# A change to a kernel

A Trainium2 kernel in Tile for eight cores. Each change is traced through the code before it is run; then its result is given, and at the end why.

## The inputs

From the reference program:

~~~python
D_MODEL = 1024
BATCH = 1
SEQ = 1024
DEPTH = 1
D_FF = 2816
MACARON_WEIGHT = 0.5
NORM_EPS = 1e-6
GLA_HEADS = 4
GLA_DK = 64
GLA_DV = 128
GLA_GATE_RANK = 16
GLA_GATE_NORMALIZER = 16.0
GLA_CHUNK = 64
RWKV_HEADS = 8
RWKV_N = 64
RWKV_DECAY_RANK = 64
RWKV_AAA_RANK = 64
RWKV_GATE_RANK = 128
RWKV_GN_EPS = 64e-5
GLA_WIDTH = GLA_HEADS * GLA_DV
RWKV_WIDTH = RWKV_HEADS * RWKV_N
MIX_WIDTH = GLA_WIDTH + RWKV_WIDTH
GLA_COLS = (GLA_HEADS * GLA_DK, GLA_HEADS * GLA_DK, GLA_WIDTH, GLA_WIDTH, GLA_GATE_RANK)
RWKV_COLS = (RWKV_WIDTH, RWKV_WIDTH, RWKV_WIDTH, RWKV_DECAY_RANK, RWKV_AAA_RANK, RWKV_GATE_RANK)
GLA_PROJ = 2 * GLA_HEADS * GLA_DK + 2 * GLA_WIDTH + GLA_GATE_RANK
RWKV_PROJ = 3 * RWKV_WIDTH + RWKV_DECAY_RANK + RWKV_AAA_RANK + RWKV_GATE_RANK
PROJ_WIDTH = GLA_PROJ + RWKV_PROJ
kernel_name = "hybrid_gla_rwkv7_macaron_block"
_first_inputs = setup_float32
~~~

The reference program's inputs, by name, type and shape, before any split over the cores:

~~~text
x: bfloat16 [1, 1024, 1024]
ffn1_norm: bfloat16 [1, 1024]
ffn1_w_gate: bfloat16 [1, 1024, 2816]
ffn1_w_up: bfloat16 [1, 1024, 2816]
ffn1_w_down: bfloat16 [1, 2816, 1024]
mix_norm: bfloat16 [1, 1024]
w_in: bfloat16 [1, 1024, 3344]
gla_alpha_w2: bfloat16 [1, 16, 256]
gla_alpha_b: bfloat16 [1, 256]
gla_norm: bfloat16 [1, 128]
rwkv_mu: bfloat16 [1, 1792]
rwkv_w0: bfloat16 [1, 512]
rwkv_w2: bfloat16 [1, 64, 512]
rwkv_a0: bfloat16 [1, 512]
rwkv_a2: bfloat16 [1, 64, 512]
rwkv_g2: bfloat16 [1, 128, 512]
rwkv_k_k: bfloat16 [1, 512]
rwkv_k_a: bfloat16 [1, 512]
rwkv_r_k: bfloat16 [1, 8, 64]
rwkv_ln_w: bfloat16 [1, 512]
rwkv_ln_b: bfloat16 [1, 512]
w_out: bfloat16 [1, 1024, 1024]
ffn2_norm: bfloat16 [1, 1024]
ffn2_w_gate: bfloat16 [1, 1024, 2816]
ffn2_w_up: bfloat16 [1, 1024, 2816]
ffn2_w_down: bfloat16 [1, 2816, 1024]
final_norm: bfloat16 [1024]
~~~

## The kernel

This version passes the check below. Parts that the changes do not touch are left out, as marked.

~~~python
import numpy as np
import ml_dtypes
import concourse.bass as bass
from concourse import mybir
from concourse.kernels.custom_comms import mesh
A = mybir.AluOpType
F = mybir.ActivationFunctionType
bf = mybir.dt.bfloat16
f32 = mybir.dt.float32
GROUPS = [list(range(8))]
D = 1024
FF = 352
MT = [(0, 128), (128, 128), (256, 96)]
GP = 1552
WIN0 = 17408
LN2_64 = 44.3614195558365
def input_shard_spec():
    ax = ("core_a", "core_b", "hbm")
    spec = {}
    for n in ("ffn1", "ffn2"):
        spec[n + "_w_gate"] = (None, None, ax)
        spec[n + "_w_up"] = (None, None, ax)
        spec[n + "_w_down"] = (None, ax, None)
    return spec
# ... lines 25 to 37 left out
        def low(a, b):
            return ((a // (2 * s)) == (b // (2 * s))) & ((a // s) % 2 == 1) & ((b // s) % 2 == 0)
# ... lines 40 to 50 left out
def kernel(tc, ins, outs):
    nc = tc.nc
    V, S, P, T = nc.vector, nc.scalar, nc.gpsimd, nc.tensor
# ... lines 54 to 56 left out
    CE = 256
    ctab = nc.inline_tensor(cnp[:, :CE].copy(), name="ctab")
    ctab2 = nc.inline_tensor(cnp[:, CE:].copy(), name="ctab2")
    x = ins["x"][0]
    out = outs[0][0]
    with tc.sbuf_pool(name="per", bufs=1) as per, \
         tc.sbuf_pool(name="tmp", bufs=1) as tmp, \
         tc.sbuf_pool(name="dbl", bufs=2) as dbl, \
         tc.sbuf_pool(name="b4", bufs=8) as b4, \
         tc.sbuf_pool(name="wpool", bufs=1) as wpool, \
         tc.psum_pool(name="pff", bufs=2) as pff, \
         tc.psum_pool(name="pmx", bufs=4) as pmx:
        def bank(dt=f32, w=512):
            t = pmx.tile([128, w], dt, name="mxbank")
            return t
        def big(shape, dt=bf):
            t = b4.tile(shape, dt, name="big4")
            return t
        cst = per.tile([128, CE], bf, name="cst")
        cst2 = per.tile([128, cnp.shape[1] - CE], bf, name="cst2")
        nc.sync.dma_start(out=cst[:], in_=ctab[:])
        def C(n):
            o, w = coff[n]
            return cst[:, o:o + w] if o < CE else cst2[:, o - CE:o - CE + w]
        ident = C("ident")
        own = tmp.tile([128, D], bf, name="nxg")
        for h in range(2):
            nc.sync.dma_start(out=own[h * 64:(h + 1) * 64, :],
                              in_=x.rearrange("(h r p) c -> h r p c", h=2, r=8)[h, bass.ds(pid, 1), :, :].squeeze(0))
        prow0 = per.tile([8, 128], bf, name="prow0")
        nc.scalar.dma_start(out=prow0[:], in_=ins["ffn1_norm"][:].flatten().rearrange("(a b) -> a b", b=128))
        xlr = tmp.tile([16, D], bf, name="act")
        nc.scalar.dma_start(out=xlr[:], in_=x.rearrange("(r p) c -> r p c", p=64)[:, 63, :])
        W = {}
        def after(tile, ap):
            P.tensor_copy(tile, ap)
        def load_ffn(n, base, gate=None):
            for wi, w in enumerate(("gate", "up")):
                tl = wpool.tile([128, 8, FF], bf, name=n + w, offset=base + wi * 5632)
                nc.sync.dma_start(out=tl[:], in_=ins["%s_w_%s" % (n, w)][0].rearrange("(a p) c -> p a c", p=128))
                W[n + w] = tl
            load_down(n, base) if gate is None else None
        def load_down(n, base, gate=None):
            tl = wpool.tile([128, 3, D], bf, name=n + "down", offset=base + 11264)
            if gate is not None:
                after(tl[:, 0, 0:1], gate)
            wd = ins[n + "_w_down"][0]
            nc.sync.dma_start(out=tl[:, 0:2, :], in_=wd[0:256, :].rearrange("(a p) c -> p a c", p=128))
            nc.sync.dma_start(out=tl[0:96, 2, :], in_=wd[256:352, :])
            W[n + "down"] = tl
        load_ffn("ffn1", 0, True)
        prow = per.tile([128, 128], bf, name="prow")
        poff, o = {}, 0
        for n, k in (("mix_norm", 8), ("ffn2_norm", 8), ("final_norm", 8),
                     ("gla_alpha_b", 2), ("gla_norm", 1), ("rwkv_mu", 14), ("rwkv_w0", 4),
                     ("rwkv_a0", 4), ("rwkv_k_k", 4), ("rwkv_k_a", 4), ("rwkv_r_k", 4),
                     ("rwkv_ln_w", 4), ("rwkv_ln_b", 4)):
            ap = ins[n]
            src = ap[:] if len(ap.shape) == 1 else ap[:].flatten()
            nc.scalar.dma_start(out=prow[o:o + k, :], in_=src.rearrange("(a b) -> a b", b=128))
            poff[n] = (o, k)
            o += k
        NP = o
        win_d = ins["w_in"][0].rearrange("(a p) c -> p a c", p=128)
        win = []
        WCOLS = ((GP + 1536, GP + 1792), (GP + 512, GP + 1024), (GP, GP + 512), (GP + 1024, GP + 1536),
                 (1536, 1552), (0, 512), (512, 1024), (1024, 1536))
        def load_win(i0, i1, gate):
            wo = WIN0 + sum((c1 - c0) * 16 for c0, c1 in WCOLS[:i0])
            for c0, c1 in WCOLS[i0:i1]:
                t = wpool.tile([128, 8, c1 - c0], bf, name="win%d" % c0, offset=wo)
                wo += (c1 - c0) * 16
                after(t[:, 0, 0:1], gate)
                nc.sync.dma_start(out=t[:], in_=win_d[:, :, c0:c1])
                win.append((c0, c1, t))
        def wcol(k, c0, cw):
            for a, b, t in win:
                if a <= c0 and c0 + cw <= b:
                    return t[:, k, c0 - a:c0 - a + cw]
            raise AssertionError((c0, cw))
        lw = per.tile([128, 512], bf, name="lw")
        g2 = per.tile([128, 512], bf, name="g2")
        aw2 = per.tile([16, 256], bf, name="aw2")
        def load_small():
            nc.sync.dma_start(out=cst2[:], in_=ctab2[:])
            nc.sync.dma_start(out=lw[0:64, :], in_=ins["rwkv_w2"][0])
            nc.sync.dma_start(out=lw[64:128, :], in_=ins["rwkv_a2"][0])
            nc.sync.dma_start(out=g2[:], in_=ins["rwkv_g2"][0])
            nc.sync.dma_start(out=aw2[:], in_=ins["gla_alpha_w2"][0])
        kc = per.tile([128, 8], f32, name="kc")
        for i, v in enumerate((1e-6, 2.0 ** -64, -LN2_64, 64e-5, 0.5 * np.log(65536.0))):
            V.memset(kc[:, i:i + 1], float(v))
        EPS, T64, M64, GEPS, HLN = [kc[:, i:i + 1] for i in range(5)]
        prm0 = per.tile([128, 8], f32, name="prm0")
        prm = per.tile([128, NP], f32, name="prm")
        def PV(n, i):
            o, k = poff[n]
            return prm[:, o + i:o + i + 1]
        def PB(n, w, o0=0, k=None):
            if n == "ffn1_norm":
                return prm0[:].unsqueeze(2).to_broadcast([128, 8, w])
            o, kk = poff[n]
            k = k or kk
            return prm[:, o + o0:o + o0 + k].unsqueeze(2).to_broadcast([128, k, w])
        shist = per.tile([128, 9, 4, 64], bf, name="shist")
        ghist = per.tile([128, 9, 2, 128], bf, name="ghist")
        xl = per.tile([128, 17, 8], bf, name="xl")
        last = per.tile([128, 8], bf, name="last")
        P.memset(xl[:, 0:1, :], 0.0)
        P.memset(last[:], 0.0)
        P.memset(shist[:, 0], 0.0)
        P.memset(ghist[:, 0], 0.0)
        def comm(o, i, stream, **kw):
            mesh.tile_mesh_einops_device(tc, o, i, replica_groups=GROUPS, stream=stream, **kw)
        def rstd_t(xt, gain, dst, n):
            sq = tmp.tile([128, 8, n], bf, name="nsq")
            xg = tmp.tile([128, 8, n], f32, name="nxg")
            S.activation(sq[:], xt, F.Square)
            V.tensor_tensor(out=xg[:], in0=xt, in1=PB(gain, n), op=A.mult)
            ps = bank()
            for d in range(8):
                T.matmul(ps[:, 0:n], lhsT=C("ones"), rhs=sq[:, d, :], start=d == 0, stop=d == 7)
            ln = tmp.tile([128, n], f32, name="nln")
            S.activation(ln[:], ps[:, 0:n], F.Ln, scale=1.0 / D, bias=EPS)
            S.activation(ln[:], ln[:], F.Exp, scale=-0.5)
            V.tensor_tensor(out=dst, in0=xg[:], in1=ln[:].unsqueeze(1).to_broadcast([128, 8, n]), op=A.mult)
        xT = [per.tile([128, 8, 65], bf, name="xT%d" % h) for h in range(2)]
        x1T = [per.tile([128, 8, 65], f32, name="x1T%d" % h) for h in range(2)]
        hall = {}
        def gather(nm, h, src):
            for q in range(2):
                t = big([128, 8, 256])
                comm(t[:], src[:, q * 4:q * 4 + 4, :].rearrange("p d t -> p (d t)"), "g%d%d" % (h, q), repeat="R p f -> S p R f")
                hall[nm, h, q] = t
        def hrhs(nm, h):
            def f(k):
                return hall[nm, h, k // 4][:].rearrange("p r (d t) -> p r d t", d=4)[:, :, k % 4, :]
            return f
        def start():
            pt = bank(bf, 1024)
            T.transpose(pt[:, 0:8], prow0[:], ident[0:8, 0:8])
            V.tensor_copy(prm0[:], pt[:, 0:8])
            pt = bank(bf, 1024)
# ... lines 200 to 204 left out
            for h in range(2):
                h1 = dbl.tile([128, 8, 64], bf, name="h2")
                rstd_t(xT[h][:, :, 1:65], "ffn1_norm", h1[:], 64)
                gather("f1", h, h1)
        def start2():
            pt = bank(bf, 1024)
            for d in range(8):
                T.transpose(pt[:, d * 16:(d + 1) * 16], xlr[:, d * 128:(d + 1) * 128], ident[0:16, 0:16])
            V.tensor_copy(xl[:, 1:17, :], pt[:, 0:128].rearrange("p (d r) -> p r d", d=8))
            for h in range(2):
                V.tensor_copy(xT[h][:, :, 0:1], xl[:, 8 * h:8 * h + 9, :][:, bass.ds(pid, 1), :].rearrange("p a d -> p d a"))
            pt = bank(bf, 1024)
            T.transpose(pt[:, 0:NP], prow[0:NP, :], ident[0:NP, 0:NP])
            V.tensor_copy(prm[:], pt[:, 0:NP])
        def ffn(n, rhs, h, w):
            act = tmp.tile([128, 3, 512], bf, name="act")
            for m, (m0, mw) in enumerate(MT):
                pg = pff.tile([128, 512], f32, name="pg")
                pu = pff.tile([128, 512], f32, name="pu")
                e = dbl.tile([128, 512], f32, name="ffe")
                for ps, wn in ((pg, "gate"), (pu, "up")):
                    for k in range(8):
                        T.matmul(ps[:mw, :], lhsT=W[n + wn][:, k, m0:m0 + mw], rhs=rhs(k), start=k == 0, stop=k == 7)
                        if k == 3:
                            yield 1.05, 0.0
                    if wn == "gate":
                        V.tensor_scalar(out=e[:mw], in0=pg[:mw, :], scalar1=-60.0, scalar2=None, op0=A.max)
                        S.activation(e[:mw], e[:mw], F.Exp, scale=-1.0)
                        S.activation(e[:mw], e[:mw], F.Ln, scale=2.0 ** -64, bias=T64[:mw])
                        S.activation(e[:mw], e[:mw], F.Exp, scale=-1.0, bias=M64[:mw])
                        V.tensor_tensor(out=e[:mw], in0=pg[:mw, :], in1=e[:mw], op=A.mult)
                    else:
                        V.tensor_tensor(out=act[:mw, m, :], in0=pu[:mw, :], in1=e[:mw], op=A.mult)
                    yield 1.05, (1.8 if m == 2 and wn == "up" else 0.0)
            recv = []
            for q in range(2):
                send = big([128, 8, 4, w])
                for dd in range(4):
                    d = q * 4 + dd
                    pd = pff.tile([128, 512], f32, name="pg" if d % 2 == 0 else "pu")
                    for m, (m0, mw) in enumerate(MT):
                        T.matmul(pd[:], lhsT=W[n + "down"][:mw, m, d * 128:(d + 1) * 128], rhs=act[:mw, m, :],
                                 start=m == 0, stop=m == 2)
                    dst = send[:, :, dd, w - 64:]
                    src = pd[:].rearrange("p (s t) -> p s t", s=8)
                    if d % 2 == 0:
                        S.copy(dst, src)
                    else:
                        V.tensor_copy(dst, src)
                    if dd != 3:
                        yield 0.8, 0.0
# ... lines 256 to 266 left out
        def fold(recv, base, dst, w):
            for q in range(2):
                ps = bank()
                for r in range(8):
                    T.matmul(ps[:, 0:4 * w], lhsT=ident, rhs=recv[q][:, r, :], start=r == 0, stop=r == 7)
                V.scalar_tensor_tensor(out=dst[:, q * 4:q * 4 + 4, :], in0=ps[:, 0:4 * w].rearrange("p (d t) -> p d t", d=4),
                                       scalar=0.5, in1=base[:, q * 4:q * 4 + 4, :], op0=A.mult, op1=A.add)
        def ffn1(h):
            recv = yield from ffn("ffn1", hrhs("f1", h), h, 65)
            if h == 0:
                load_win(4, 8, recv[1][:, 0, 0:1])
            fold(recv, xT[h], x1T[h], 65)
            yield 2.1, 1.5
        HV = (slice(0, 64), slice(64, 128))
        def pair(ps, n=4):
            return ps[:, 0:n * 64].rearrange("p (a b) -> p a b", a=n)
        def mm8(ps, lhs, rhs, o=0, start=True, stop=True, n=4):
            for u in range(n):
                for p in HV:
                    T.matmul(ps[p, o + u * 64:o + (u + 1) * 64], lhsT=lhs[p, u, :], rhs=rhs[p, u, :], start=start, stop=stop)
            return ps
        def tr8(ps, src, o=0, n=4):
            for u in range(n):
                for p in HV:
                    T.transpose(ps[p, o + u * 64:o + (u + 1) * 64], src[p, u, :], ident[p, p])
        def bmask(nm, n=4):
            return C(nm).unsqueeze(1).to_broadcast([128, n, 64])
        def f4(nm, dt=f32, pool=tmp):
            return pool.tile([128, 4, 64], dt, name=nm)
        def pj(hm, dst, c0, cw, shift):
            for k in range(8):
                T.matmul(dst, lhsT=wcol(k, c0, cw), rhs=hm[:, k, (0 if shift else 1):65], start=k == 0, stop=k == 7)
        def sigmoid(t, sp=slice(None)):
            S.activation(t, t, F.Exp, scale=-1.0)
            S.activation(t, t, F.Ln, scale=2.0 ** -64, bias=T64[sp])
            S.activation(t, t, F.Exp, scale=-1.0, bias=M64[sp])
        hms, mixTs, done = {}, {}, set()
        def mixer(h):
            hm = hms[h]
            mixT = mixTs[h] = dbl.tile([128, 8, 64], bf, name="mixT")
            pm = tmp.tile([128, 14, 64], f32, name="pm")
            def group(j0, n):
                ps = bank()
                for j in range(n):
                    pj(hm, ps[:, j * 65:(j + 1) * 65], GP + (j0 + j) * 128, 128, True)
                pr = dbl.tile([128, n, 65], f32, name="pr")
                dl = dbl.tile([128, n, 64], f32, name="dl")
                S.copy(pr[:], ps[:, 0:n * 65].rearrange("p (a b) -> p a b", a=n))
                V.tensor_tensor(out=dl[:], in0=pr[:, :, 0:64], in1=pr[:, :, 1:65], op=A.subtract)
                V.tensor_tensor(out=dl[:], in0=dl[:], in1=PB("rwkv_mu", 64, j0, n), op=A.mult)
                V.tensor_tensor(out=pm[:, j0:j0 + n], in0=dl[:], in1=pr[:, :, 1:65], op=A.add)
            r_, k_, v_ = pm[:, 0:4], pm[:, 4:8], pm[:, 8:12]
            group(12, 2)
            lr = tmp.tile([128, 2, 64], f32, name="lr")
            lrb = tmp.tile([128, 2, 64], bf, name="lrb")
            V.tensor_scalar(out=lr[:, 0], in0=pm[:, 12], scalar1=2.0, scalar2=-60.0, op0=A.mult, op1=A.max)
            V.tensor_scalar(out=lr[:, 1], in0=pm[:, 13], scalar1=-60.0, scalar2=None, op0=A.max)
            sigmoid(lr[:])
            V.tensor_scalar(out=lrb[0:64, 0, :], in0=lr[0:64, 0, :], scalar1=2.0, scalar2=-1.0, op0=A.mult, op1=A.add)
            V.tensor_copy(lrb[64:128, 0, :], pm[64:128, 12, :])
            V.tensor_copy(lrb[:, 1, :], lr[:, 1, :])
            yield 0.6, 0.0
            group(4, 4)
            kk = f4("kk")
            sq = f4("kksq", bf)
            V.tensor_tensor(out=kk[:], in0=k_, in1=PB("rwkv_k_k", 64), op=A.mult)
            S.activation(sq[:], kk[:], F.Square)
            yield 1.2, 1.6
# ... lines 335 to 339 left out
            sg = tmp.tile([128, 2, 4, 64], f32, name="sg")
            for w, nm in enumerate(("rwkv_w0", "rwkv_a0")):
                V.tensor_tensor(out=sg[:, w], in0=pair(pz2[w]), in1=PB(nm, 64), op=A.add)
                V.tensor_scalar(out=sg[:, w], in0=sg[:, w], scalar1=-60.0, scalar2=None, op0=A.max)
                sigmoid(sg[:, w])
# ... lines 345 to 348 left out
            S.activation(inv[:], inv[:], F.Ln, scale=65536.0)
            S.activation(inv[:], inv[:], F.Exp, scale=-0.5, bias=HLN)
            V.tensor_tensor(out=kk[:], in0=kk[:], in1=inv[:], op=A.mult)
            cd = float(np.exp(-0.5))
            cs = tmp.tile([128, 2, 4, 64], f32, name="cs")
            V.tensor_tensor_scan(out=cs[:, 0].rearrange("p a b -> p (a b)"), data0=C("reset"),
                                 data1=sg[:, 0].rearrange("p a b -> p (a b)"), initial=0.0, op0=A.mult, op1=A.add)
            V.tensor_tensor(out=cs[:, 1], in0=cs[:, 0], in1=sg[:, 0], op=A.subtract)
            ew = tmp.tile([128, 2, 4, 64], f32, name="ew")
            en = f4("en")
            S.activation(en[:], cs[:, 0], F.Exp, scale=cd)
            S.activation(ew[:], cs[:], F.Exp, scale=-cd)
            a_ = sg[:, 1]
            at, bt, kt = f4("at", bf), f4("bt", bf), f4("kt", bf)
            rt = f4("rt", bf, dbl)
            bb = f4("bb")
            V.tensor_tensor(out=bb[:], in0=kk[:], in1=a_, op=A.mult)
            V.tensor_tensor(out=bb[:], in0=bb[:], in1=en[:], op=A.mult)
            S.copy(bt[:], bb[:])
            V.scalar_tensor_tensor(out=at[:], in0=kk[:], scalar=-1.0, in1=ew[:, 1], op0=A.mult, op1=A.mult)
            yield 0.4, 0.0
            group(0, 4)
            yield 1.2, 0.0
            group(8, 4)
            vb = f4("vb", bf)
            S.copy(vb[:], v_)
            if h == 1:
                load_ffn("ffn2", WIN0)
                done.add("ffn2w")
            yield 1.2, 3.0
            aabT, aab, aakT = f4("aabT", bf), f4("aab", bf), f4("aakT", bf)
            ps = mm8(bank(), bt, at)
            V.tensor_tensor(out=aabT[:], in0=pair(ps), in1=bmask("su"), op=A.mult)
            ps = mm8(bank(), at, bt)
            V.tensor_tensor(out=aab[:], in0=pair(ps), in1=bmask("sl"), op=A.mult)
            Tm, Tt = f4("Tm0", bf), f4("Tt0", bf)
            V.tensor_tensor(out=Tm[:], in0=aab[:], in1=bmask("lv1"), op=A.mult)
            V.tensor_tensor(out=Tm[:], in0=Tm[:], in1=bmask("id"), op=A.add)
            V.tensor_tensor(out=Tt[:], in0=aabT[:], in1=bmask("lv1t"), op=A.mult)
            V.tensor_tensor(out=Tt[:], in0=Tt[:], in1=bmask("id"), op=A.add)
            yield 0.4, 1.6
            ka, kp = f4("ka"), f4("inv")
            wcb = ew[:, 0, :, 63:64].to_broadcast([128, 4, 64])
            bw, kw = f4("bw", bf), f4("kw", bf)
            dgw = f4("en")
            vc = f4("vc", bf)
            tk = dbl.tile([128, 3, 4, 64], bf, name="tk")
            vtk, bwt, kwt = tk[:, 0], tk[:, 1], tk[:, 2]
            xg = tmp.tile([128, 4, 2, 64], bf, name="xg")
            arT = dbl.tile([128, 2, 4, 64], bf, name="arT")
            gate = f4("gate", f32, dbl)
            off = f4("off", f32, dbl)
            def side0():
                V.scalar_tensor_tensor(out=ka[:], in0=a_, scalar=-1.0, in1=PB("rwkv_k_a", 64), op0=A.add, op1=A.mult)
                V.scalar_tensor_tensor(out=ka[:], in0=ka[:], scalar=1.0, in1=k_, op0=A.add, op1=A.mult)
                V.tensor_tensor(out=kp[:], in0=ka[:], in1=en[:], op=A.mult)
                S.copy(kt[:], kp[:])
                P.tensor_tensor(out=bw[:], in0=bb[:], in1=wcb, op=A.mult)
                P.tensor_tensor(out=kw[:], in0=kp[:], in1=wcb, op=A.mult)
                P.tensor_tensor(out=dgw[:], in0=bmask("id"), in1=wcb, op=A.mult)
                ps = bank()
                T.matmul(ps[:, 0:256], lhsT=C("bdones"), rhs=vb[:].rearrange("p a b -> p (a b)"), start=True, stop=True)
                V.scalar_tensor_tensor(out=vc[:], in0=pair(ps), scalar=-1.0 / 64, in1=v_, op0=A.mult, op1=A.add)
            def side1():
                ps = mm8(bank(), kt, at)
                V.tensor_tensor(out=aakT[:], in0=pair(ps), in1=bmask("su"), op=A.mult)
                p1 = bank(bf, 1024)
                tr8(p1, vc, 0)
                tr8(p1, at, 256)
                S.copy(vtk.rearrange("p a b -> p (a b)"), p1[:, 0:256])
                S.copy(xg[:, :, 0, :], p1[:, 256:512].rearrange("p (a b) -> p a b", a=4))
            def side2():
                ps = mm8(bank(), aakT, vtk)
                S.copy(xg[:, :, 1, :], pair(ps))
                p1 = bank(bf, 1024)
                tr8(p1, bw, 0)
                tr8(p1, kw, 256)
                S.copy(tk[:, 1:3].rearrange("p c a b -> p (c a b)"), p1[:, 0:512])
                P.tensor_tensor(out=rt[:], in0=r_, in1=ew[:, 0], op=A.mult)
            def side3():
                ps = bank()
                mm8(ps, bt, rt, 0)
                mm8(ps, kt, rt, 256)
                V.tensor_tensor(out=arT[:].rearrange("p a b c -> p (a b) c"), in0=pair(ps, 8), in1=bmask("ui", 8), op=A.mult)
            def side4():
                pg2 = bank()
                for u in range(4):
                    T.matmul(pg2[:, u * 64:(u + 1) * 64], lhsT=g2[:, u * 128:(u + 1) * 128], rhs=lrb[:, 1, :], start=True, stop=True)
                S.copy(gate[:], pair(pg2))
                rk = f4("kksq", bf)
                P.tensor_tensor(out=ka[:], in0=ka[:], in1=PB("rwkv_r_k", 64), op=A.mult)
                P.tensor_tensor(out=rk[:], in0=ka[:], in1=r_, op=A.mult)
                pbn = bank()
                T.matmul(pbn[:, 0:256], lhsT=C("bdones"), rhs=rk[:].rearrange("p a b -> p (a b)"), start=True, stop=True)
                V.tensor_tensor(out=off[:], in0=pair(pbn), in1=v_, op=A.mult)
                P.tensor_tensor(out=off[:], in0=off[:], in1=PB("rwkv_ln_b", 64), op=A.add)
                P.tensor_tensor(out=off[:], in0=off[:], in1=gate[:], op=A.mult)
                P.tensor_tensor(out=gate[:], in0=gate[:], in1=PB("rwkv_ln_w", 64), op=A.mult)
            sides = [(side0, 0.2), (side1, 0.6), (side2, 0.6), (side3, 0.4), (side4, 0.4)]
            def seed(X):
                ps = bank()
                T.matmul(ps[:, 0:256], lhsT=ident, rhs=X, start=True, stop=False)
                return ps
            def add8(ps, lhs, rhs):
                for u in range(4):
                    for p in HV:
                        T.matmul(ps[p, u * 64:(u + 1) * 64], lhsT=lhs[p, u, :], rhs=rhs[p, u, :], start=False, stop=u == 3)
            def flat(t):
                return t.rearrange("p a b -> p (a b)")
            for li, s in enumerate((2, 4, 8, 16, 32)):
                Z = f4("Z", bf)
                ps = mm8(bank(), aabT, Tm)
                V.tensor_tensor(out=Z[:], in0=pair(ps), in1=bmask("lv%d" % s), op=A.mult)
                psM = seed(flat(Tm[:])) if s != 32 else None
                psT = seed(flat(Tt[:]))
                sides[li][0]()
                yield 0.6 + sides[li][1], 0.2
                if s != 32:
                    add8(psM, Tt, Z)
                    Tm = f4("Tm%d" % ((li + 1) % 2), bf)
                    S.copy(Tm[:], pair(psM))
                add8(psT, Z, Tt)
                Tt = f4("Tt%d" % ((li + 1) % 2), bf)
                V.tensor_copy(Tt[:], pair(psT))
                yield 0.4, 0.6
            gh = dbl.tile([128, 4, 2, 64], bf, name="gh")
            ps = bank()
            for u in range(4):
                for p in HV:
                    T.matmul(ps[p, u * 128:(u + 1) * 128], lhsT=Tt[p, u, :], rhs=xg[p, u].rearrange("p a b -> p (a b)"),
                             start=True, stop=True)
            S.copy(gh[:, 0:2].rearrange("p a b c -> p (a b c)"), ps[:, 0:256])
            V.tensor_copy(gh[:, 2:4].rearrange("p a b c -> p (a b c)"), ps[:, 256:512])
            yield 0.4, 0.7
            G, H = gh[:, :, 0, :], gh[:, :, 1, :]
            rsend = tmp.tile([128, 2, 4, 64], bf, name="rsend")
            ps = mm8(bank(), G, bwt)
            V.tensor_tensor(out=rsend[:, 0], in0=pair(ps), in1=dgw[:], op=A.add)
            ps = bank()
            for u in range(4):
                for p in HV:
                    o = ps[p, u * 64:(u + 1) * 64]
                    T.matmul(o, lhsT=bwt[p, u, :], rhs=H[p, u, :], start=True, stop=False)
                    T.matmul(o, lhsT=kwt[p, u, :], rhs=vtk[p, u, :], start=False, stop=True)
            S.copy(rsend[:, 1], pair(ps))
            if h == 0:
                rrecv = tmp.tile([128, 8, 2, 4, 64], bf, name="rrecv")
            else:
                rrecv = wpool.tile([128, 8, 2, 4, 64], bf, name="rrecv1", offset=WIN0 + 17408)
            comm(rrecv[:].rearrange("p r a b c -> p r (a b c)"), rsend[:].rearrange("p a b c -> p (a b c)"), "s%d" % h,
                 repeat="R p f -> S p R f")
            ps = mm8(bank(), G, arT[:, 0])
            qT = f4("qT", bf, dbl)
            V.tensor_tensor(out=qT[:], in0=pair(ps), in1=rt[:], op=A.add)
            ps = bank()
            for u in range(4):
                for p in HV:
                    o = ps[p, u * 64:(u + 1) * 64]
                    T.matmul(o, lhsT=vtk[p, u, :], rhs=arT[p, 1, u, :], start=True, stop=False)
                    T.matmul(o, lhsT=H[p, u, :], rhs=arT[p, 0, u, :], start=False, stop=True)
            yi = f4("yi", f32, dbl)
            S.copy(yi[:], pair(ps))
            yield 1.0, 4.5
            if h == 1:
                while "chain" not in done:
                    yield 0.0, 0.5
                V.tensor_copy(shist[:, 0], shist[:, 8])
            sh = shist
            nst = 8 if h == 0 else 7
            c0 = 0
            if h == 0:
                V.tensor_copy(sh[:, 1], rrecv[:, 0, 1])
                c0 = 1
            ps = seed(flat(rrecv[:, c0, 1]))
            for c in range(c0, nst):
                nx = seed(flat(rrecv[:, c + 1, 1])) if c + 1 < nst else None
# ... lines 525 to 548 left out
        def gla(h):
# ... lines 550 to 552 left out
            alr = tmp.tile([16, 64], bf, name="alr")
# ... lines 554 to 564 left out
            zb = tmp.tile([128, 2, 64], f32, name="zb")
            V.tensor_tensor(out=zb[:], in0=pair(pz, 2), in1=PB("gla_alpha_b", 64), op=A.add)
            az = tmp.tile([128, 2, 64], f32, name="az")
# ... lines 568 to 571 left out
            ex = tmp.tile([128, 4, 2, 64], f32, name="cs")
# ... lines 573 to 582 left out
            qt = tmp.tile([128, 2, 64], bf, name="gqt")
            qh = dbl.tile([128, 2, 64], bf, name="gqh")
            gk = tmp.tile([128, 2, 64], bf, name="gk")
            gkh = tmp.tile([128, 2, 64], bf, name="gkh")
# ... lines 587 to 590 left out
            gsend = tmp.tile([128, 260], bf, name="gsend")
# ... lines 592 to 602 left out
            vst = dbl.tile([128, 2, 128], bf, name="vst")
# ... lines 604 to 608 left out
            go = dbl.tile([128, 256], f32, name="go")
            gl = tmp.tile([128, 256], f32, name="gl")
            V.tensor_scalar(out=go[:], in0=pgo[:, 0:256], scalar1=-60.0, scalar2=None, op0=A.max)
            V.tensor_scalar(out=gl[:], in0=pgo[:, 0:256], scalar1=PV("gla_norm", 0), scalar2=None, op0=A.mult)
            sigmoid(go[:])
            P.tensor_tensor(out=go[:], in0=gl[:], in1=go[:], op=A.mult)
# ... lines 615 to 617 left out
            ght = tmp.tile([128, 2, 64], bf, name="ght")
            V.tensor_copy(ght[:], pt[:, 0:128].rearrange("p (a b) -> p a b", a=2))
            psc = mm8(bank(), gk, qt, n=2)
            sct = dbl.tile([128, 2, 64], bf, name="sct")
            V.tensor_tensor(out=sct[:], in0=pair(psc, 2), in1=bmask("ui", 2), op=A.mult)
            yield 0.2, 0.5
            pb = bank()
            for j in range(2):
                for p in HV:
                    T.matmul(pb[p, j * 128:(j + 1) * 128], lhsT=ght[p, j, :], rhs=vst[p, j, :], start=True, stop=True)
            S.copy(gsend[:, 0:256], pb[:, 0:256])
            if h == 0:
                grecv = tmp.tile([128, 8, 260], bf, name="grecv")
            else:
                grecv = wpool.tile([128, 8, 260], bf, name="grecv1", offset=WIN0 + 17408 + 8192)
            comm(grecv[:], gsend[:], "t%d" % h, repeat="R p f -> S p R f")
            yield 0.2, 6.0
            if h == 1:
                while "gchain" not in done:
                    yield 0.0, 0.5
                V.tensor_copy(ghist[:, 0], ghist[:, 8])
            gdc = tmp.tile([128, 8, 2], f32, name="gdc")
            V.tensor_tensor(out=gdc[:], in0=grecv[:, :, 256:258], in1=grecv[:, :, 258:260], op=A.add)
            for c in range(8 if h == 0 else 7):
                for j in range(2):
                    V.scalar_tensor_tensor(out=ghist[:, c + 1, j], in0=ghist[:, c, j], scalar=gdc[:, c, j:j + 1],
                                           in1=grecv[:, c, j * 128:(j + 1) * 128], op0=A.mult, op1=A.add)
                yield 0.0, 0.6
            done.add("gchain")
            sz = tmp.tile([128, 2, 128], bf, name="s0")
            V.tensor_copy(sz[:], ghist[:, bass.ds(pid, 1), :, :].squeeze(1))
            yield 0.0, 0.5
            po = [bank(), bank()]
# ... lines 651 to 655 left out
            osq = tmp.tile([128, 256], bf, name="yb")
# ... lines 657 to 664 left out
            ors = tmp.tile([128, 256], f32, name="gl")
            S.activation(ors[:], ps[:, 0:256], F.Ln, scale=1.0 / 128, bias=EPS)
            S.activation(ors[:], ors[:], F.Exp, scale=-0.5)
            P.tensor_tensor(out=mixT[:, 0:4, :].rearrange("p a b -> p (a b)"), in0=go[:], in1=ors[:], op=A.mult)
            done.add("gla%d" % h)
            yield 0.2, 1.5
        def mix_out(h):
            mixT = mixTs[h]
            while "gla%d" % h not in done:
                yield 0.0, 0.5
            ps = bank()
            for d in range(8):
                for k in range(8):
                    T.matmul(ps[:, d * 64:(d + 1) * 64], lhsT=W["out"][:, k, d * 128:(d + 1) * 128], rhs=mixT[:, k, :],
                             start=k == 0, stop=k == 7)
            x2 = x1T[h][:, :, 1:65]
            V.tensor_tensor(out=x2, in0=ps[:].rearrange("p (d t) -> p d t", d=8), in1=x2, op=A.add)
            yield 2.0, 1.3
            h2 = dbl.tile([128, 8, 64], bf, name="h2")
            rstd_t(x2, "ffn2_norm", h2[:], 64)
            gather("f2", h, h2)
            yield 0.3, 6.0
        def ffn2(h):
# ... lines 688 to 691 left out
            yo = dbl.tile([128, 8, 64], bf, name="h2")
# ... lines 693 to 697 left out
            ys = tmp.tile([64, D], bf, name="ew")
# ... lines 699 to 701 left out
            for q in range(4):
                yall = big([64, 8, 256])
                comm(yall[:], ys[:, q * 256:(q + 1) * 256], "g%d%d" % (h, q % 2), repeat="R p f -> S p R f")
                nc.sync.dma_start(out=ov[:, :, q * 256:(q + 1) * 256], in_=yall[:])
            yield 0.5, 0.0
        tasks = []
        def spawn(prio, gen, at):
            tasks.append([prio, gen, at])
        clock = [0.0]
        def step(t, msg=None):
            try:
                cost, lat = t[1].send(msg)
            except StopIteration:
                tasks.remove(t)
                return
            clock[0] += cost
            t[2] = clock[0] + lat
        def half(h):
            me = yield
            me[0] = 0 if h == 0 else 4
            yield from ffn1(h)
            if h == 1:
                done.add("ffn1")
            me[0] = 1 if h == 0 else 3
            hm = hms[h] = dbl.tile([128, 8, 65], bf, name="hm")
            rstd_t(x1T[h][:], "mix_norm", hm[:], 65)
            yield 0.3, 1.8
            g = mixer(h)
            first = next(g)
            spawn(2 if h == 0 else 3.5, gla(h), clock[0] + 3.0)
            yield first
            yield from g
            if h == 0:
                while "ffn1" not in done:
                    yield 0.0, 0.5
                W["out"] = wpool.tile([128, 8, D], bf, name="wout", offset=0)
                nc.sync.dma_start(out=W["out"][:], in_=ins["w_out"][0].rearrange("(a p) c -> p a c", p=128))
            yield from mix_out(h)
            me[0] = 5 if h == 0 else 6
            while "ffn2w" not in done:
                yield 0.0, 0.5
            yield from ffn2(h)
        start()
        load_down("ffn1", 0, hall["f1", 0, 1][:, 0, 0:1])
        load_small()
        load_win(0, 4, hall["f1", 0, 1][:, 0, 0:1])
        start2()
        for h in range(2):
            g = half(h)
            next(g)
            tasks.append([0, g, 0.0])
        with tc.manual_schedule(engines={mybir.EngineType.PE}):
            for t in list(tasks):
                step(t, t)
            while tasks:
                t = min(tasks, key=lambda t: (max(t[2], clock[0]), t[0]))
                clock[0] = max(clock[0], t[2])
                step(t)
~~~

## The check

Each version is built for the chip and then run in the instruction-level simulator with its race detector on. The run must end, and the outputs must be finite and agree with the reference within bounds. A version can fail by a data race, a semaphore race, a deadlock, NaN or inf, wrong values, a read of memory that it has not written, or a refusal by the build. The simulator fills memory that was never written with NaN and refuses most reads of bytes that still belong to an earlier tile. Tile gives a tile its slot at its first write; tiles of one tag take their slots in the order in which the code first writes them, while other ready work may be reordered; a deadlock over slots is found when the kernel is built.

## Change 1, to the kernel above

~~~diff
--- before.py
+++ after.py
@@ -80,13 +80,15 @@
             return cst[:, o:o + w] if o < CE else cst2[:, o - CE:o - CE + w]
         ident = C("ident")
         own = tmp.tile([128, D], bf, name="nxg")
+        first = tc.manual_schedule(engines={mybir.EngineType.SP})
+        first.__enter__()
         for h in range(2):
             nc.sync.dma_start(out=own[h * 64:(h + 1) * 64, :],
                               in_=x.rearrange("(h r p) c -> h r p c", h=2, r=8)[h, bass.ds(pid, 1), :, :].squeeze(0))
         prow0 = per.tile([8, 128], bf, name="prow0")
-        nc.scalar.dma_start(out=prow0[:], in_=ins["ffn1_norm"][:].flatten().rearrange("(a b) -> a b", b=128))
+        nc.sync.dma_start(out=prow0[:], in_=ins["ffn1_norm"][:].flatten().rearrange("(a b) -> a b", b=128))
         xlr = tmp.tile([16, D], bf, name="act")
-        nc.scalar.dma_start(out=xlr[:], in_=x.rearrange("(r p) c -> r p c", p=64)[:, 63, :])
+        nc.sync.dma_start(out=xlr[:], in_=x.rearrange("(r p) c -> r p c", p=64)[:, 63, :])
         W = {}
         def after(tile, ap):
             P.tensor_copy(tile, ap)
@@ -105,7 +107,9 @@
             nc.sync.dma_start(out=tl[0:96, 2, :], in_=wd[256:352, :])
             W[n + "down"] = tl
         load_ffn("ffn1", 0, True)
+        first.__exit__(None, None, None)
         prow = per.tile([128, 128], bf, name="prow")
+        prow_src = []
         poff, o = {}, 0
         for n, k in (("mix_norm", 8), ("ffn2_norm", 8), ("final_norm", 8),
                      ("gla_alpha_b", 2), ("gla_norm", 1), ("rwkv_mu", 14), ("rwkv_w0", 4),
@@ -113,7 +117,7 @@
                      ("rwkv_ln_w", 4), ("rwkv_ln_b", 4)):
             ap = ins[n]
             src = ap[:] if len(ap.shape) == 1 else ap[:].flatten()
-            nc.scalar.dma_start(out=prow[o:o + k, :], in_=src.rearrange("(a b) -> a b", b=128))
+            prow_src.append((o, k, src.rearrange("(a b) -> a b", b=128)))
             poff[n] = (o, k)
             o += k
         NP = o
@@ -138,6 +142,8 @@
         g2 = per.tile([128, 512], bf, name="g2")
         aw2 = per.tile([16, 256], bf, name="aw2")
         def load_small():
+            for o, k, src in prow_src:
+                nc.sync.dma_start(out=prow[o:o + k, :], in_=src)
             nc.sync.dma_start(out=cst2[:], in_=ctab2[:])
             nc.sync.dma_start(out=lw[0:64, :], in_=ins["rwkv_w2"][0])
             nc.sync.dma_start(out=lw[64:128, :], in_=ins["rwkv_a2"][0])
@@ -172,7 +178,7 @@
             sq = tmp.tile([128, 8, n], bf, name="nsq")
             xg = tmp.tile([128, 8, n], f32, name="nxg")
             S.activation(sq[:], xt, F.Square)
-            V.tensor_tensor(out=xg[:], in0=xt, in1=PB(gain, n), op=A.mult)
+            P.tensor_tensor(out=xg[:], in0=xt, in1=PB(gain, n), op=A.mult)
             ps = bank()
             for d in range(8):
                 T.matmul(ps[:, 0:n], lhsT=C("ones"), rhs=sq[:, d, :], start=d == 0, stop=d == 7)
@@ -221,18 +227,22 @@
             for m, (m0, mw) in enumerate(MT):
                 pg = pff.tile([128, 512], f32, name="pg")
                 pu = pff.tile([128, 512], f32, name="pu")
-                e = dbl.tile([128, 512], f32, name="ffe")
+                e = tmp.tile([128, 512], f32, name="ffe")
+                g = tmp.tile([128, 512], f32, name="ffg")
                 for ps, wn in ((pg, "gate"), (pu, "up")):
                     for k in range(8):
                         T.matmul(ps[:mw, :], lhsT=W[n + wn][:, k, m0:m0 + mw], rhs=rhs(k), start=k == 0, stop=k == 7)
                         if k == 3:
                             yield 1.05, 0.0
                     if wn == "gate":
-                        V.tensor_scalar(out=e[:mw], in0=pg[:mw, :], scalar1=-60.0, scalar2=None, op0=A.max)
-                        S.activation(e[:mw], e[:mw], F.Exp, scale=-1.0)
+                        V.tensor_scalar(out=g[:mw], in0=pg[:mw, :], scalar1=-60.0, scalar2=None, op0=A.max)
+                        S.activation(e[:mw], g[:mw], F.Exp, scale=-1.0)
                         S.activation(e[:mw], e[:mw], F.Ln, scale=2.0 ** -64, bias=T64[:mw])
                         S.activation(e[:mw], e[:mw], F.Exp, scale=-1.0, bias=M64[:mw])
-                        V.tensor_tensor(out=e[:mw], in0=pg[:mw, :], in1=e[:mw], op=A.mult)
+                        if m < 2:
+                            P.tensor_tensor(out=e[:mw], in0=g[:mw], in1=e[:mw], op=A.mult)
+                        else:
+                            V.tensor_tensor(out=e[:mw], in0=g[:mw], in1=e[:mw], op=A.mult)
                     else:
                         V.tensor_tensor(out=act[:mw, m, :], in0=pu[:mw, :], in1=e[:mw], op=A.mult)
                     yield 1.05, (1.8 if m == 2 and wn == "up" else 0.0)
@@ -302,6 +312,8 @@
             S.activation(t, t, F.Exp, scale=-1.0, bias=M64[sp])
         hms, mixTs, done = {}, {}, set()
         def mixer(h):
+            while h == 1 and "front0" not in done:
+                yield 0.0, 0.3
             hm = hms[h]
             mixT = mixTs[h] = dbl.tile([128, 8, 64], bf, name="mixT")
             pm = tmp.tile([128, 14, 64], f32, name="pm")
@@ -312,8 +324,9 @@
                 pr = dbl.tile([128, n, 65], f32, name="pr")
                 dl = dbl.tile([128, n, 64], f32, name="dl")
                 S.copy(pr[:], ps[:, 0:n * 65].rearrange("p (a b) -> p a b", a=n))
-                V.tensor_tensor(out=dl[:], in0=pr[:, :, 0:64], in1=pr[:, :, 1:65], op=A.subtract)
-                V.tensor_tensor(out=dl[:], in0=dl[:], in1=PB("rwkv_mu", 64, j0, n), op=A.mult)
+                E = P if j0 in (0, 8) else V
+                E.tensor_tensor(out=dl[:], in0=pr[:, :, 0:64], in1=pr[:, :, 1:65], op=A.subtract)
+                E.tensor_tensor(out=dl[:], in0=dl[:], in1=PB("rwkv_mu", 64, j0, n), op=A.mult)
                 V.tensor_tensor(out=pm[:, j0:j0 + n], in0=dl[:], in1=pr[:, :, 1:65], op=A.add)
             r_, k_, v_ = pm[:, 0:4], pm[:, 4:8], pm[:, 8:12]
             group(12, 2)
@@ -373,9 +386,12 @@
             vb = f4("vb", bf)
             S.copy(vb[:], v_)
             if h == 1:
-                load_ffn("ffn2", WIN0)
-                done.add("ffn2w")
+                W["out"] = wpool.tile([128, 8, D], bf, name="wout", offset=WIN0)
+                nc.sync.dma_start(out=W["out"][:], in_=ins["w_out"][0].rearrange("(a p) c -> p a c", p=128))
+                done.add("wout")
             yield 1.2, 3.0
+            while h == 1 and "inv0" not in done:
+                yield 0.0, 0.3
             aabT, aab, aakT = f4("aabT", bf), f4("aab", bf), f4("aakT", bf)
             ps = mm8(bank(), bt, at)
             V.tensor_tensor(out=aabT[:], in0=pair(ps), in1=bmask("su"), op=A.mult)
@@ -403,6 +419,7 @@
                 V.scalar_tensor_tensor(out=ka[:], in0=ka[:], scalar=1.0, in1=k_, op0=A.add, op1=A.mult)
                 V.tensor_tensor(out=kp[:], in0=ka[:], in1=en[:], op=A.mult)
                 S.copy(kt[:], kp[:])
+                P.tensor_tensor(out=rt[:], in0=r_, in1=ew[:, 0], op=A.mult)
                 P.tensor_tensor(out=bw[:], in0=bb[:], in1=wcb, op=A.mult)
                 P.tensor_tensor(out=kw[:], in0=kp[:], in1=wcb, op=A.mult)
                 P.tensor_tensor(out=dgw[:], in0=bmask("id"), in1=wcb, op=A.mult)
@@ -424,7 +441,6 @@
                 tr8(p1, bw, 0)
                 tr8(p1, kw, 256)
                 S.copy(tk[:, 1:3].rearrange("p c a b -> p (c a b)"), p1[:, 0:512])
-                P.tensor_tensor(out=rt[:], in0=r_, in1=ew[:, 0], op=A.mult)
             def side3():
                 ps = bank()
                 mm8(ps, bt, rt, 0)
@@ -444,7 +460,7 @@
                 P.tensor_tensor(out=off[:], in0=off[:], in1=PB("rwkv_ln_b", 64), op=A.add)
                 P.tensor_tensor(out=off[:], in0=off[:], in1=gate[:], op=A.mult)
                 P.tensor_tensor(out=gate[:], in0=gate[:], in1=PB("rwkv_ln_w", 64), op=A.mult)
-            sides = [(side0, 0.2), (side1, 0.6), (side2, 0.6), (side3, 0.4), (side4, 0.4)]
+            sides = [(side0, 0.2), (side4, 0.4), (side1, 0.6), (side2, 0.6), (side3, 0.4)]
             def seed(X):
                 ps = bank()
                 T.matmul(ps[:, 0:256], lhsT=ident, rhs=X, start=True, stop=False)
@@ -462,6 +478,8 @@
                 psM = seed(flat(Tm[:])) if s != 32 else None
                 psT = seed(flat(Tt[:]))
                 sides[li][0]()
+                if li == 1:
+                    done.add("front%d" % h)
                 yield 0.6 + sides[li][1], 0.2
                 if s != 32:
                     add8(psM, Tt, Z)
@@ -471,6 +489,7 @@
                 Tt = f4("Tt%d" % ((li + 1) % 2), bf)
                 V.tensor_copy(Tt[:], pair(psT))
                 yield 0.4, 0.6
+            done.add("inv%d" % h)
             gh = dbl.tile([128, 4, 2, 64], bf, name="gh")
             ps = bank()
             for u in range(4):
@@ -494,7 +513,7 @@
             if h == 0:
                 rrecv = tmp.tile([128, 8, 2, 4, 64], bf, name="rrecv")
             else:
-                rrecv = wpool.tile([128, 8, 2, 4, 64], bf, name="rrecv1", offset=WIN0 + 17408)
+                rrecv = wpool.tile([128, 8, 2, 4, 64], bf, name="rrecv1", offset=WIN0 + 16384)
             comm(rrecv[:].rearrange("p r a b c -> p r (a b c)"), rsend[:].rearrange("p a b c -> p (a b c)"), "s%d" % h,
                  repeat="R p f -> S p R f")
             ps = mm8(bank(), G, arT[:, 0])
@@ -626,10 +645,7 @@
                 for p in HV:
                     T.matmul(pb[p, j * 128:(j + 1) * 128], lhsT=ght[p, j, :], rhs=vst[p, j, :], start=True, stop=True)
             S.copy(gsend[:, 0:256], pb[:, 0:256])
-            if h == 0:
-                grecv = tmp.tile([128, 8, 260], bf, name="grecv")
-            else:
-                grecv = wpool.tile([128, 8, 260], bf, name="grecv1", offset=WIN0 + 17408 + 8192)
+            grecv = big([128, 8, 260])
             comm(grecv[:], gsend[:], "t%d" % h, repeat="R p f -> S p R f")
             yield 0.2, 6.0
             if h == 1:
@@ -639,9 +655,11 @@
             gdc = tmp.tile([128, 8, 2], f32, name="gdc")
             V.tensor_tensor(out=gdc[:], in0=grecv[:, :, 256:258], in1=grecv[:, :, 258:260], op=A.add)
             for c in range(8 if h == 0 else 7):
-                for j in range(2):
-                    V.scalar_tensor_tensor(out=ghist[:, c + 1, j], in0=ghist[:, c, j], scalar=gdc[:, c, j:j + 1],
-                                           in1=grecv[:, c, j * 128:(j + 1) * 128], op0=A.mult, op1=A.add)
+                V.scalar_tensor_tensor(out=ghist[:, c + 1, 0], in0=ghist[:, c, 0], scalar=gdc[:, c, 0:1],
+                                       in1=grecv[:, c, 0:128], op0=A.mult, op1=A.add)
+                t1 = tmp.tile([128, 128], f32, name="gt1")
+                P.tensor_scalar(out=t1[:], in0=ghist[:, c, 1], scalar1=gdc[:, c, 1:2], scalar2=None, op0=A.mult)
+                P.tensor_tensor(out=ghist[:, c + 1, 1], in0=t1[:], in1=grecv[:, c, 128:256], op=A.add)
                 yield 0.0, 0.6
             done.add("gchain")
             sz = tmp.tile([128, 2, 128], bf, name="s0")
@@ -718,10 +736,11 @@
             t[2] = clock[0] + lat
         def half(h):
             me = yield
-            me[0] = 0 if h == 0 else 4
+            me[0] = 0 if h == 0 else 0.5
             yield from ffn1(h)
             if h == 1:
-                done.add("ffn1")
+                load_ffn("ffn2", 0)
+                done.add("ffn2w")
             me[0] = 1 if h == 0 else 3
             hm = hms[h] = dbl.tile([128, 8, 65], bf, name="hm")
             rstd_t(x1T[h][:], "mix_norm", hm[:], 65)
@@ -731,11 +750,8 @@
             spawn(2 if h == 0 else 3.5, gla(h), clock[0] + 3.0)
             yield first
             yield from g
-            if h == 0:
-                while "ffn1" not in done:
-                    yield 0.0, 0.5
-                W["out"] = wpool.tile([128, 8, D], bf, name="wout", offset=0)
-                nc.sync.dma_start(out=W["out"][:], in_=ins["w_out"][0].rearrange("(a p) c -> p a c", p=128))
+            while "wout" not in done:
+                yield 0.0, 0.5
             yield from mix_out(h)
             me[0] = 5 if h == 0 else 6
             while "ffn2w" not in done:
~~~

### Trace

1. Hunks in order.
- SP gets a manual schedule around the first loads; `prow0`, `xlr` move from the ACT queue to SP.
- `prow` loads move into `load_small`.
- `xg` in `rstd_t` moves to `P`.
- `ffe` goes from `dbl` to `tmp`; new tag `ffg`; SiLU reads `g`, partly on `P`.
- `mixer(1)` waits for "front0", then for "inv0"; `dl` goes to `P` for j0 0 and 8.
- `wout` goes to WIN0, loaded in `mixer(1)`; `rt` moves to `side0`; `side4` runs second.
- `rrecv1` goes to WIN0+16384; `grecv` becomes `big4`.
- The `ghist` column 1 chain goes to `P` through `gt1`.
- Half 1 gets priority 0.5 in `ffn1`; `ffn2` weights go to base 0; `half` waits for "wout".

2. Operands on `P`. The Trainium skill says GpSimd cannot touch PSUM. `xg` reads `xT`, `x1T` and `prm`/`prm0`. The SiLU product reads `g` and `e`. `dl` reads `pr`, copied by `S.copy(pr[:], ps...)`. The state chain reads `ghist`, `gdc`, `grecv`. All are SBUF, so no moved operand breaks that rule.

3. Is `prow` written before its read? `load_small()` is called before `start2()`, whose transpose reads `prow[0:NP, :]`. `poff` and `NP` are still computed in the outer loop. The `o, k` inside `load_small` are its own locals. The data dependency orders the rest.

4. The first SP schedule holds `own`, `prow0`, `xlr`, and the gate and up weights. With `gate=True`, `load_down` is skipped. None of these loads waits on a compute result, so a fixed order cannot close a cycle.

5. SiLU values: `g = max(pg, -60)` replaces raw `pg` as the factor. Below -60 the product is of order 60·e^-60, about zero in either form. For m=2, `g[:96]` and `e[:96]` are written before being read. The values hold.

6. Does one `ffe` slot suffice with two interleaved halves? Half 1's first step stops at k=3 of the gate, before any write of `e`. Half 0 at priority 0 then runs m=0,1,2 without latency, reaching 1.8 only after the last `act` product. Half 1's first `e` is therefore written after half 0's last `e` reader in code order. Within a half, `e` for m+1 follows the up product of m, whose PE work is earlier. The latency after the two down halves lies in left-out lines of `ffn`. On the printed yields no cycle appears.

7. Weight offsets. WCOLS from 17408: 256 columns to 21504, 512 to 29696, 512 to 37888, 512 to 46080, then the GLA windows. `wout` takes 16384 bytes, 17408 to 33792. `rrecv1` takes 8192, 33792 to 41984. Both lie inside RWKV windows, and `wout` is created after `group(8, 4)` of half 1, the last reader. GLA windows stay untouched. `ffn2` at 0 reaches 11264+6144=17408, ending exactly at WIN0, after `ffn1(1)` has issued its last matmul. Tile orders the overwrites behind earlier accesses.

8. Space: `ffe` twice in `dbl` becomes `ffe` plus `ffg` in `tmp`, the same 4096 bytes. `gt1` adds 512; `grecv` frees 4160 from `tmp`. `big4` tiles of 8·260·2=4160 equal the 8·4·65·2=4160 of `send`, so that slot does not grow.

9. Slot order for `mixer(1)` starting at "front0", set after `side0` and `side4`.
- `pm`: the last half 0 readers are `rt`, `vc`, `rk`, `off`, all in those two sides; their matmuls precede in PE order.
- `lrb`: its reader is `side4`'s gate matmul, also earlier.
- `en`: `dgw` (0) is read by `rsend` after the inversion, so `en` (1) waits; its consumer `bt` (1) reaches PE only after "inv0". ACT is not manually ordered, so other copies may pass it.
- `kksq`, `inv`: the second half 0 tile is written in `side0`/`side4`, before half 1's; so is the one half 0 tile of `ka` and of `bw`.
- `at`, `bt`: half 0's late PE reads come before "inv0".
After "inv0" no yield separates `done.add` from the `gh` matmuls, so `xg` and `Tt` readers precede half 1's writers. Each wait points backwards in PE order.

10. Moved sides: `side4` needs `ka`, `lrb`, `v_`, all ready after `side0`. `side1` needs `kt`, `vc`; `side2` needs `aakT`, `vtk`; `side3` needs `rt`, now from `side0`. `rk` reuses `kksq`, whose reader is past. Names and producers match.

11. Flags: `mix_out(0)` needs "wout", set by `mixer(1)` after "front0" and before its "inv0" wait. `mixer(0)` waits for neither flag of half 1. "ffn2w" follows `ffn1(1)`. The generators have no circular wait.

12. Does `gla(1)` start before `mixTs[1]` exists? `first = next(g)` may now return from the "front0" loop, before `mixTs[h] = ...`, and `gla(1)` is spawned 3.0 later. The line in `gla` that fetches `mixT` is left out. `mixer(0)` needs at least about 13 units to reach "front0". It runs during `ffn1(1)`'s exchange, whose latency is left out, then the 1.5 and 1.8 latencies, then 3.0. The margin is narrow and undecidable from the printed lines; a miss would be a KeyError while building.

13. PSUM banks: `pmx` has 4. `mixer(1)` holds `psM`, `psT` across a yield, and the half 0 chain can hold `nx`. One transient bank remains for sides, enough if each side drains in turn. `po` takes two banks at once; whether that can meet the other three depends on left-out lines in `gla` and the chain.

14. State chain: `ghist[:, c+1, 0]` by `V` and `[:, c+1, 1]` by `P` are disjoint and tracked. `sz` of half 0 is read in the same step as `done.add("gchain")`, before half 1 rewrites slot 0. `gt1` has one slot, written and read on `P` in turn.

15. Weighing: no printed line gives a certain fault. The riskiest new overwrite is `wout` over the RWKV windows, closed by its place after `group(8, 4)` of half 1. The residual risks are the early `gla(1)` of step 12 (a build failure) and bank pressure from step 13 (a deadlock). The forecast is a pass.

Verdict before the run: it passes the check (chance of passing: 66 in 100).

### Result

The version deadlocked.

~~~text
concourse.bass_interp.DeadlockException: Deadlock detected!
Tile en_1361 (needed by I-1362, InstActivation from kernel.py::372) is waiting for a slot of tag 'en' (without tag= or offset=, a tile's tag is its name) of pool 'tmp' (bufs=1); all of that tag's slots are held by en_1045.
Tile cs_1608 (needed by I-1609, InstTensorScalarPtr from kernel.py::593) is waiting for a slot of tag 'cs' (without tag= or offset=, a tile's tag is its name) of pool 'tmp' (bufs=1); all of that tag's slots are held by cs_1357.
If the tiles on a line above must be live at the same time, raise bufs= for their tag or give some of them another tag.
Core 0, ins I-1370, InstTensorTensor from kernel.py::379 deadlocked waiting for instruction I-1362, InstActivation from kernel.py::372 to complete in instruction I-1370
Core 0, ins I-1371, InstTensorCopy from kernel.py::380 deadlocked waiting for instruction I-1370, InstTensorTensor from kernel.py::379 to complete in instruction I-1371
Core 0, ins I-1610, InstTensorTensor from kernel.py::597 deadlocked waiting for instruction I-1609, InstTensorScalarPtr from kernel.py::593 to complete in instruction I-1610
Core 0, ins I-1611, InstTensorScalarPtr from kernel.py::598 deadlocked waiting for instruction I-1610, InstTensorTensor from kernel.py::597 to complete in instruction I-1611
Core 0, ins I-1612, InstTensorScalarPtr from kernel.py::599 deadlocked waiting for instruction I-1611, InstTensorScalarPtr from kernel.py::598 to complete in instruction I-1612
Core 0, ins I-1613, InstTensorTensor from kernel.py::600 deadlocked waiting for instruction I-1609, InstTensorScalarPtr from kernel.py::593 to complete in instruction I-1613
Core 0, ins I-1614, InstActivation from kernel.py::601 deadlocked waiting for instruction I-1612, InstTensorScalarPtr from kernel.py::599 to complete in instruction I-1614
[cut]
~~~

## Trying a fix

The first line says the write of `en_1361` at line 372 waits for `en_1045`. Tag `en` serves `en` and `dgw`; `dgw` of half 0 is the later and is last read by `rsend[:, 0]`, behind `mm8(bank(), G, bwt)`. `done.add("inv0")` precedes the `gh` yield, so half 1 can put `mm8(bank(), bt, at)` on PE ahead of that matmul; its `bt` (line 380) needs `bb` (379), hence `en_1361`. Starting `mixer(1)` at "front0" set this off; step 9 missed the yield. In the second line `cs_1608`, likely `ex` of `gla(1)`, waits for `cs_1357`, which line 372 must read; dependent GLA matmuls likely close the same circle. The list is cut before PE. The repair taken is separate slots; whether moving "inv0" leaves the GLA path open depends on left-out lines. The reused tags `inv` and `kksq` have their half 0 readers before "front0".

~~~diff
--- before.py
+++ after.py
@@ -407,5 +407,5 @@
             wcb = ew[:, 0, :, 63:64].to_broadcast([128, 4, 64])
             bw, kw = f4("bw", bf), f4("kw", bf)
-            dgw = f4("en")
+            dgw = f4("dgw")
             vc = f4("vc", bf)
             tk = dbl.tile([128, 3, 4, 64], bf, name="tk")
~~~

With its own tag, `en` of half 0 is last read in `side0`, before "front0", so `en` of half 1 waits only backwards and then frees `cs`. `dgw` of half 1 feeds only its late `rsend`. The tag costs 1024 bytes per partition in `tmp`, within the 3648 net that `grecv` and `gt1` freed. Hidden risks remain: four `pmx` banks shared by both halves, and slots named in left-out lines. A pass is more likely than not. Chance of passing: 73 in 100.

The patched version passed the check.

The run confirms that a separate slot for `dgw` clears the deadlock for the check; the patched version was not run on a chip. It cures the fault without adding order and gives up only 1024 bytes per partition. It does not show which route closed the circle. "moving "inv0" leaves the GLA path open" rests, like both uses of "likely" there, on left-out lines of `gla`.

## Why change 1 failed

Tile releases a slot only after every access to the tile that holds it, and on a manually ordered PE, for a tag with `bufs=1`, that release must not depend on work queued behind an instruction that needs the next tile of the tag. The first half is Tile's rule; the PE order comes from the code. Before the change, priority 4 for half 1 in `ffn1` likely kept its mixer behind half 0's `rsend`; no flag enforced it.

On a chip. The build stops while the instructions are being ordered, so no program exists and nothing reaches a chip.

The trace in hindsight. Step 9 met the exact pair and assumed that after "inv0" means after `rsend`. The `gh` yield has 0.7 of latency against a 0.3 poll, so half 1 can be chosen in between despite its lower priority. "Each wait points backwards in PE order" is therefore false.

Step 9 also did not follow `cs`, which `ex` in `gla` shares with the mixer and whose half 1 tile is read by the waiting Exp.

The shared `en` tag already stood in the earlier passing kernel. The early `gla(1)` of step 12 and the bank pressure of step 13 remain in the patched version, which passes. The "13 units" of step 12 hold on the printed yields of `mixer`: 6.2 of cost and 7.0 of latency before "front0" make 13.2.

To carry over. When a change lets two generators interleave on a manually ordered PE, trace each tag whose slots the two can fill to the last reader of every tile that shares it. Then check that no `yield` before PE work on which that reader depends lets the other generator queue PE work that needs the slot.
